# A change to a kernel

A Trainium2 kernel in raw Bass for eight cores. Each change is traced through the code before it is run; then its result is given, and at the end why.

## The inputs

From the reference program:

~~~python
D_MODEL = 1024
BATCH = 32
SEQ = 2048
DEPTH = 1
HEAD_DIM = 64
N_HEADS = D_MODEL // HEAD_DIM
N_HEADS_NA = N_HEADS // 2
N_HEADS_DIL = N_HEADS - N_HEADS_NA
GRID_W = 64
NA_ROWS_MAX = 8
NA_COLS = 16
DIL_PAIRS = ((128, 1), (512, 4), (2048, 16))
ROPE_THETA = 10000.0
N_GROUPS = 4
EXPERTS_PER_GROUP = 8
N_EXPERTS = N_GROUPS * EXPERTS_PER_GROUP
TOP_K_IN_GROUP = 2
D_EXPERT = 512
PLE_DIM = 256
EPS = 1e-6
NEG = -1e30
kernel_name = "hybrid_na_dilated_hiermoe_encoder"
def setup_inputs(seed: int = 0) -> dict:
    key = jax.random.key(seed)
    ks = jax.random.split(key, 23)
    f32 = jnp.float32
    D = D_MODEL
    na_w = N_HEADS_NA * HEAD_DIM
    dil_w = N_HEADS_DIL * HEAD_DIM
    def nrm(k, shape, sc):
        return sc * jax.random.normal(k, shape, f32)
    def gain(k, shape):
        return 1.0 + 0.05 * jax.random.normal(k, shape, f32)
    return {
        "x": nrm(ks[0], (BATCH, SEQ, D), 1.0),
        "p": nrm(ks[1], (DEPTH, BATCH, SEQ, PLE_DIM), 1.0),
        "g_attn": gain(ks[2], (DEPTH, D)),
        "w_qkv": nrm(ks[3], (DEPTH, D, 3 * D), D ** -0.5),
        "q_norm_na": gain(ks[4], (DEPTH, HEAD_DIM)),
        "k_norm_na": gain(ks[5], (DEPTH, HEAD_DIM)),
        "rpb_na": nrm(ks[6], (DEPTH, N_HEADS_NA, 2 * NA_ROWS_MAX - 1, 2 * NA_COLS - 1), 0.5),
        "q_norm_dil": gain(ks[7], (DEPTH, HEAD_DIM)),
        "k_norm_dil": gain(ks[8], (DEPTH, HEAD_DIM)),
        "g_out_na": gain(ks[9], (DEPTH, na_w)),
        "g_out_dil": gain(ks[10], (DEPTH, dil_w)),
        "w_o": nrm(ks[11], (DEPTH, D, D), D ** -0.5),
        "g_ffn": gain(ks[12], (DEPTH, D)),
        "w_router_group": nrm(ks[13], (DEPTH, D, N_GROUPS), D ** -0.5),
        "b_router_group": nrm(ks[14], (DEPTH, N_GROUPS), 0.01),
        "w_router_expert": nrm(ks[15], (DEPTH, N_GROUPS, D, EXPERTS_PER_GROUP), D ** -0.5),
        "b_router_expert": nrm(ks[16], (DEPTH, N_GROUPS, EXPERTS_PER_GROUP), 0.01),
        "w_exp_gate": nrm(ks[17], (DEPTH, N_EXPERTS, D, D_EXPERT), D ** -0.5),
        "w_exp_up": nrm(ks[18], (DEPTH, N_EXPERTS, D, D_EXPERT), D ** -0.5),
        "w_exp_down": nrm(ks[19], (DEPTH, N_EXPERTS, D_EXPERT, D), D_EXPERT ** -0.5),
        "g_ple": gain(ks[20], (DEPTH, D)),
        "w_ple_gate": nrm(ks[21], (DEPTH, D, D), D ** -0.5),
        "w_ple_proj": nrm(ks[22], (DEPTH, PLE_DIM, D), PLE_DIM ** -0.5),
    }
~~~

## The kernel

This version passes the check below. Parts that the changes do not touch are left out, as marked.

~~~python
import contextlib
import numpy as np
import concourse.bass as bass
import concourse.mybir as mybir
from concourse.bass_utils import run_bass_kernel_spmd
F32 = mybir.dt.float32
BF16 = mybir.dt.bfloat16
U8 = mybir.dt.uint8
I32 = mybir.dt.int32
ALU = mybir.AluOpType
AF = mybir.ActivationFunctionType
AX = mybir.AxisListType
S = 2048
D = 1024
NCH = 16
NCORES = 8
EPS = 1e-6
SEM_EPOCH = 12000
class Buf:
    __slots__ = ("name", "last_w", "readers", "excl")
    def __init__(self, name="", excl=False):
        self.name = name
        self.last_w = None
        self.readers = []
        self.excl = excl
# ... lines 26 to 52 left out
def _pop(h):
    top, x = h[0], h.pop()
# ... lines 55 to 69 left out
class Prog:
# ... lines 71 to 74 left out
        self.insts = []
        self.dsems = []
        self.last = {}
# ... lines 78 to 89 left out
    def op(self, eng, fn, reads=(), writes=(), dsem=None, indep=False, extra=()):
        ins = Inst(eng, fn, dsem is not None, dsem)
        deps = {}
        xr = [b for b in reads if b.excl]
        if xr:
            writes = list(writes) + xr
        if indep:
            reads_d, writes_d = (), ()
        else:
            reads_d, writes_d = reads, writes
        for b in reads_d:
            if b.last_w is not None:
                deps[id(b.last_w)] = b.last_w
        for b in writes_d:
            if b.last_w is not None:
                deps[id(b.last_w)] = b.last_w
            for r in b.readers:
                deps[id(r)] = r
        if eng in self.bar_pending:
            self.bar_pending.discard(eng)
            for d in self.bar_deps:
                if d.is_dma or d.eng != eng:
                    deps[id(d)] = d
        for d in extra:
            deps[id(d)] = d
        for d in deps.values():
            if d is ins:
                continue
            ins.odeps.append(d)
            if d.eng == "pe" and eng == "pe" and not d.is_dma and dsem is None:
                continue
            ins.deps.append(d)
            d.need_inc = True
        for b in reads:
            b.readers.append(ins)
        for b in writes:
            b.last_w = ins
            b.readers = []
        self.insts.append(ins)
        if ins.is_dma:
            if not dsem.free:
                self.dmas_since.append(ins)
        else:
            self.last[eng] = ins
        return ins
    def reorder(self, i0):
# ... lines 136 to 141 left out
        for i, x in enumerate(seg):
            if x.is_dma and x.dsem.group:
                grp.setdefault(id(x.dsem), set()).add(i)
        for i, x in enumerate(seg):
            pre = {pos[id(d)] for d in x.odeps if id(d) in pos}
            for d in x.odeps:
                if d.is_dma and d.dsem.group and not d.dsem.free:
                    pre |= grp.get(id(d.dsem), set())
# ... lines 150 to 153 left out
            if x.is_dma:
                if id(x.dsem) in lastd:
                    pre.add(lastd[id(x.dsem)])
                lastd[id(x.dsem)] = i
# ... lines 158 to 160 left out
        base = {"pe": (0.25, 0.0), "act": (0.4, 0.0), "dve": (0.4, 0.0), "pool": (0.4, 0.0), "sp": (0.35, 0.0)}
# ... lines 162 to 211 left out
    def emit(self, stack, final_wait=()):
# ... lines 213 to 236 left out
        for ins in self.insts:
            e = self.E[ins.eng]
            need = {}
            for d in ins.deps:
                key = d.sem
# ... lines 242 to 262 left out
        self.t = stack.enter_context(nc.sbuf_tensor("arena", [128, nbytes], U8))
        self.n = nbytes
        self.top = 0
        self.peak = 0
    def alloc(self, shape, dtype):
        isz = 2 if dtype == BF16 else 4
        n = int(np.prod(shape))
        size = (n * isz + 63) // 64 * 64
        off = self.top
        self.last_off = off
        self.top += size
        self.peak = max(self.peak, self.top)
        assert self.top <= self.n, f"SBUF arena overflow {self.top} > {self.n}"
        ap = self.t[:, off:off + n * isz].bitcast(dtype)
        if len(shape) == 2:
            ap = ap.rearrange("p (a b) -> p a b", a=shape[0])
        elif len(shape) == 3:
            ap = ap.rearrange("p (a b c) -> p a b c", a=shape[0], b=shape[1])
        return ap
def _rope_tables():
    half = 32
# ... lines 284 to 326 left out
def _na_bias_gather_index():
# ... lines 328 to 334 left out
    ri = np.clip(2 * dl + kr - qr + 7, 0, 14) + 0 * c
# ... lines 336 to 347 left out
NE_X = 32
NT_MAX = 256
NWB = 5
QEND = 0.88
def build_program(nseq=4):
    nc = bass.Bass("TRN2", target_bir_lowering=False)
    def din(name, shape):
        return nc.dram_tensor(name, list(shape), F32, kind="ExternalInput").ap()
    x = din("x", [nseq, S, D])
    pin = din("p", [nseq, S, 256])
# ... lines 358 to 371 left out
    c_cos = din("c_cos", [S, 32])
    c_sin = din("c_sin", [S, 32])
# ... lines 374 to 381 left out
    out = nc.dram_tensor("out", [nseq, S, D], F32, kind="ExternalOutput").ap()
    NTOK = nseq * S
# ... lines 384 to 386 left out
    NT = 2 * NTOK // 128 + NE_X
    dXM = nc.dram_tensor("dXM", [NTOK, D], F32).ap()
    dH = nc.dram_tensor("dH", [NTOK, D], BF16).ap()
    dPerm = nc.dram_tensor("dPerm", [NE_X * CAP + 4096, 2], I32).ap()
    dW = [nc.dram_tensor(f"dW{i}", [NE_X, 128, 2048], BF16).ap() for i in range(6)]
    dY = nc.dram_tensor("dY", [2 * NTOK + NE_X * 256, D], F32).ap()
    dHT = nc.dram_tensor("dHT", [NCH, 128, D], BF16).ap()
    dV = nc.dram_tensor("dV", [NCH, 128, 384], BF16).ap()
# ... lines 395 to 397 left out
    dRp = nc.dram_tensor("dRp", [NCH, 128, 256], F32).ap()
    dTbl = nc.dram_tensor("dTbl", [2 * 128, 4], I32).ap()
    P = Prog(nc)
    stack = contextlib.ExitStack()
    ARN = 212736
    ar = Arena(nc, stack, ARN)
    AR0 = nc.sbuf_base - ARN
    ps = [stack.enter_context(nc.psum_tensor(f"ps{i}", [128, 512], F32))[:, :] for i in range(8)]
    bPS = [Buf(f"ps{i}", excl=True) for i in range(8)]
    def op(eng, fn, r=(), w=(), dsem=None, indep=False, extra=(), cost=None):
        x = P.op(eng, fn, r, w, dsem, indep, extra)
        x.cost = cost
        return x
# ... lines 411 to 429 left out
    def ts(eng, o, a, s1, s2, op0, op1, r, w):
        c = 0.25 if eng == "pool" else 0.12 + 0.00062 * fe(o)
        if s2 is None:
# ... lines 433 to 438 left out
    def cp(eng, o, i, r, w):
        if eng == "act":
            op("act", lambda e: e.copy(out=o, in_=i), r, w, cost=0.17 + 0.00083 * fe(o))
        else:
            op(eng, lambda e: e.tensor_copy(out=o, in_=i), r, w, cost=0.14 + 0.00107 * fe(o))
# ... lines 444 to 466 left out
    run = ar.alloc([5, NE_X], F32)
    persist_top = ar.top
# ... lines 469 to 479 left out
    gat, got = (ar.alloc([8], F32) for _ in range(2))
    setup_top = ar.top
    OT = [None, ar.alloc([4, S], BF16)]
    v23_top = ar.top
    V23 = [ar.alloc([NCH, 384], BF16) for _ in range(2)]
    dead_off = ar.top
# ... lines 486 to 502 stand in the diff
    hTf = ar.alloc([8, 512], F32)
    Lg = ar.alloc([4, 36], F32)
    LgT = ar.alloc([512], F32)
    rtmp = ar.alloc([10, 4, 8], F32)
    rA = [ar.alloc([4, NE_X], F32) for _ in range(2)]
    rO = ar.alloc([4, NE_X], BF16)
    rk = [ar.alloc([4, NE_X], F32) for _ in range(2)]
    assert ar.top <= dead_off
    ar.top = mainA_top
    bC, bTri, bC2 = Buf("consts"), Buf("tri"), Buf("consts2")
    bWp, bWo = Buf("wp"), Buf("wo")
    bQK = [[Buf(f"qk{i}_{c}") for c in range(NCH)] for i in range(2)]
    bV = [[Buf(f"v{i}_{c}") for c in range(NCH)] for i in range(2)]
    bV23 = [Buf("v2"), Buf("v3")]
    bHT = [Buf() for _ in range(3)]
    bE = [Buf() for _ in range(3)]
    bPm = [Buf() for _ in range(6)]
    bEB = [Buf(), Buf()]
    bNf, bQb, bRp, bS8, bRb, bHt = ([Buf(), Buf()] for _ in range(6))
    bBt, bSqT, bJ, bL, bRt = (Buf() for _ in range(5))
    bHTf = [Buf() for _ in range(4)]
    bLT = Buf()
    bXT = [Buf() for _ in range(3)]
    bCol = [Buf() for _ in range(6)]
    bOT = [[[Buf() for _ in range(4)] for _ in range(4)] for _ in range(2)]
# ... lines 528 to 530 left out
    bDW, bDH, bPerm = Buf("dW"), Buf("dH"), Buf("perm")
    bDHs = [Buf(), Buf()]
    bXM = [Buf() for _ in range(NCK)]
    bDHT = [Buf() for _ in range(NCH)]
    bDV = [Buf() for _ in range(NCH)]
# ... lines 536 to 548 left out
    sHl = [P.dma_sem(f"hl{i}") for i in range(3)]
# ... lines 550 to 557 left out
    sWi = [P.dma_sem(f"wi{i}", free=True) for i in range(NWB)]
    sSet = [P.dma_sem(f"set{i}") for i in range(8)]
# ... lines 560 to 572 left out
    cp("dve", ident_b, ident_f, [bC], [bC2])
    ts("dve", gain_na[:, 0:256], gain_na[:, 0:256], 0.125, None, ALU.mult, None, [bC], [bC2])
    ts("dve", run[:, 0, :], crow[:, 0:32], float(CAP), None, ALU.mult, None, [bC], [bRun])
    for i in range(2):
        for z in (64, 256):
            op("pool", lambda e, i=i, z=z: e.memset(VT[i][:, :, z:z + 64], 1.0), [], bV[i])
    ncast = [0]
    def cast_part():
        n = ncast[0]
        if n >= 6 * NE_X:
            return
        ncast[0] += 1
        e, m = n // 6, n % 6
        src = (w_eg, w_eu, w_ed)[m // 2][e, :, 2048 * (m % 2):2048 * (m % 2) + 2048]
        op("pool", lambda en: en.dma_start(out=dW[m][e], in_=src), [], [bDW], sCast, True, (P.last["act"],))
# ... lines 588 to 591 left out
    def setup_steps():
        st = []
        ar.top = setup_top
        wf = [ar.alloc([4, 768], F32) for _ in range(2)]
        wb = ar.alloc([8, 768], BF16)
        XB = bV23 + [b for r in bOT[1] for b in r]
        qk1 = QKT[1].rearrange("p a t -> p (a t)")
        cs = qk1[:, 6144:8192].bitcast(F32).rearrange("p (a c j) -> p a c j", a=2, c=NCH)
        gd = sqT.rearrange("p a t -> p (a t)")[:, 0:512].bitcast(F32)
        tb = ar.alloc([NCH, 4, 64], F32).rearrange("p c (m t) j -> p c m t j", m=2)
        assert ar.top <= setup_end
# ... lines 603 to 619 left out
        def rp():
            for t in range(2):
                for m in range(2):
                    for h in range(2):
# ... lines 624 to 628 left out
                        stt(o, cs[:, m], sc, g.unsqueeze(1).to_broadcast([128, NCH, 32]), ALU.mult, ALU.mult,
# ... lines 630 to 656 left out
        ar.top = setup_top
# ... lines 658 to 681 left out
    QA, QB, M0, M1 = 4, 5, 6, 7
    SB = [0, 1]
# ... lines 684 to 686 left out
    def load_wo(g):
        dma("sp", Wo.rearrange("p k n -> p (k n)"), dWo[g], [bDWo[g]], [bWo], sWo_)
    def qkv_steps(s, p, par):
        is_na = p < 2
# ... lines 691 to 729 left out
        def post2(c):
            i = c % 2
            tt("dve", nf[i].rearrange("p (h d) -> p h d", h=8), ps[QA].rearrange("p (h d) -> p h d", h=8),
               s8[i].unsqueeze(2).to_broadcast([128, 8, 64]), ALU.mult, [bPS[QA], bS8[i]], [bNf[i]])
            if is_na:
                tt("dve", qb[i], nf[i], gain_na, ALU.mult, [bNf[i]] + CONST, [bQb[i]])
            else:
                for t in range(2):
                    v = nf[i][:, 256 * t:256 * t + 256].rearrange("p (h u j) -> p h u j", h=4, u=2)
                    b = Bt[:, 256 * t:256 * t + 256].rearrange("p (h u j) -> p h u j", h=4, u=2)
                    for u in range(2):
                        sg = rope[i][:, 1, t, 32 * u:32 * u + 32].unsqueeze(1).to_broadcast([128, 4, 32])
                        tt("dve", b[:, :, u, :], v[:, :, 1 - u, :], sg, ALU.mult, [bNf[i], bRp[i]], [bBt])
                    v4 = nf[i][:, 256 * t:256 * t + 256].rearrange("p (h j) -> p h j", h=4)
                    cg = rope[i][:, 0, t, :].unsqueeze(1).to_broadcast([128, 4, 64])
                    tt("dve", v4, v4, cg, ALU.mult, [bNf[i], bRp[i]], [bNf[i]])
                tt("dve", qb[i], nf[i], Bt, ALU.add, [bNf[i], bBt], [bQb[i]])
        def tr_(c):
            i = c % 2
            pt = ps[QB].bitcast(BF16)[:, 512:1024]
            for j in range(4):
                tr(pt[:, j * 128:(j + 1) * 128], qb[i][:, j * 128:(j + 1) * 128], ident_b, [bQb[i]] + CONST, [bPS[QB]])
            cp("act", QKT[par][:, :, c * 128:(c + 1) * 128], pt.rearrange("p (a t) -> p a t", a=4),
               [bPS[QB]], [bQK[par][c]])
        st = []
# ... lines 755 to 758 left out
        if not is_na:
            st.append(lambda: rload(0))
        for c in range(NCH + 1):
            if c < NCH:
                if p == 0:
                    if c + 2 < NCH:
                        st.append(lambda c=c: xload(c + 2))
                    if c + 1 < NCH:
                        st.append(lambda c=c: norm(c + 1))
                elif c + 2 < NCH:
                    st.append(lambda c=c: hload(c + 2))
                if not is_na and c + 1 < NCH:
# ... lines 771 to 775 left out
            if c < NCH:
                st.append(lambda c=c: post2(c))
        return st
    def v_lhsT(base, c, hl):
        a = base[:, c, :]
        o = 192 * (hl // 2) + 64 * (hl % 2)
        return a[:, o:o + 128]
    def units(p, hl, half):
        groups = []
        if p < 2:
            tiles, touched = [], set()
            for kc in range(NCH):
                for qc in range(8 * half, 8 * half + 8):
# ... lines 789 to 791 left out
            for g0 in range(0, len(tiles), 4):
                g = tiles[g0:g0 + 4]
                its, ms = [], []
                for j, (kc, qc, t) in enumerate(g):
                    if its and its[-1]["kc"] == kc and its[-1]["q"] + its[-1]["n"] == 128 * qc:
                        its[-1]["n"] += 128
                    else:
                        its.append(dict(kc=kc, q=128 * qc, n=128, c0=128 * j))
# ... lines 800 to 803 left out
                for it in its:
                    it["outs"] = []
                    qs = it["q"] - 1024 * half
                    for i in range(it["n"] // 128):
# ... lines 808 to 810 left out
                        o = it["outs"]
# ... lines 812 to 816 left out
                groups.append((its, ms))
# ... lines 818 to 823 left out
        for r in range(16):
            raw.append(dict(pat=2, r=r, kt=0, a=64 * half, b=64 * half + 64, st=16))
        p2 = []
        for r in range(4):
            for kt in range(4):
                a, b = win(kt, 256 * half, 256 * half + 256, 512)
# ... lines 830 to 832 left out
        for kt in range(16):
            a, b = win(kt, 1024 * half, 1024 * half + 1024, 2048)
            if a < b:
                p1.append(dict(pat=0, r=0, kt=kt, a=a, b=b, st=1))
        if half == 1:
# ... lines 838 to 850 left out
        for g in groups:
            ms = []
            for it in g:
# ... lines 854 to 858 left out
                it["outs"] = []
                L = 512 // it["st"]
                base = (1024 // it["st"]) * half
                a, b = it["a"] - base, it["b"] - base
                b0 = a
                while a < b:
                    e = min(b, (a // L + 1) * L)
                    it["outs"].append((a // L, (a % L) * it["st"] + it["r"], it["st"], e - a, it["c0"] + a - b0))
# ... lines 867 to 873 stand in the diff
        allq = bQK[par]
        gctr = attn_ctr
        def eb_load(hl):
            h8 = 4 * (p % 2) + hl
            dma("sp", EB[hl % 2].rearrange("p t f -> p (t f)"), dEB[h8], [bDEB[h8]], [bEB[hl % 2]], sEBl[hl % 2])
        def mk_s(g, n, hl):
            its, ms = g
            pair, sub = hl // 2, hl % 2
            rows = slice(64 * sub, 64 * sub + 64)
            kT = QKT[par][rows, 2 + pair, :]
            qT = QKT[par][rows, pair, :]
            def go():
                bk = SB[n % 2]
                width = 0
                for it in its:
                    o = ps[bk][:, it["c0"]:it["c0"] + it["n"]]
                    if is_na:
                        lk = kT[:, 128 * it["kc"]:128 * it["kc"] + 128]
                        rq = qT[:, it["q"]:it["q"] + it["n"]]
                        rd = [allq[it["kc"]]] + [allq[it["q"] // 128 + i] for i in range(it["n"] // 128)]
                    else:
                        f = it["st"]
                        k3 = kT.rearrange("p (i f) -> p f i", f=f)[:, it["r"], :]
                        q3 = qT.rearrange("p (i f) -> p f i", f=f)[:, it["r"], :]
                        lk = k3[:, 128 * it["kt"]:128 * it["kt"] + 128]
                        rq = q3[:, it["a"]:it["b"]]
                        rd = allq if f > 1 else [allq[it["kt"]]] + [allq[i] for i in range(it["a"] // 128, (it["b"] + 127) // 128)]
                    mm(o, lk, rq, True, True, rd, [bPS[bk]])
                    width = it["c0"] + it["n"]
                e_ = Eb[n % 3]
                act(e_[:, 0:width], ps[bk][:, 0:width], AF.Exp, [bPS[bk]], [bE[n % 3]])
                pm = Pb[n % 6]
                for m in ms:
                    if is_na:
                        c0, ln, t0 = m
                        tt("dve", pm[:, c0:c0 + 128 * ln].rearrange("p (t f) -> p t f", f=128),
                           e_[:, c0:c0 + 128 * ln].rearrange("p (t f) -> p t f", f=128), EB[hl % 2][:, t0:t0 + ln, :],
                           ALU.mult, [bE[n % 3], bEB[hl % 2]], [bPm[n % 6]])
                    else:
                        c0, ln, x0, w = m
                        mk = Mx[:, x0:x0 + w]
                        if ln == 1:
                            tt("dve", pm[:, c0:c0 + w], e_[:, c0:c0 + w], mk, ALU.mult, [bE[n % 3], bTri], [bPm[n % 6]])
                        else:
                            tt("dve", pm[:, c0:c0 + ln * w].rearrange("p (t f) -> p t f", f=w),
                               e_[:, c0:c0 + ln * w].rearrange("p (t f) -> p t f", f=w),
                               mk.unsqueeze(1).to_broadcast([128, ln, w]), ALU.mult, [bE[n % 3], bTri], [bPm[n % 6]])
            return go
        def mk_pv(g, n, hl, seen, left):
            its, _ = g
            def go():
                pm = Pb[n % 6]
                for it in its:
                    if is_na:
                        lv, rv = v_lhsT(VT[par], it["kc"], hl), bV[par][it["kc"]]
                    elif it["pat"] == 0:
                        lv, rv = v_lhsT(VT[par], it["kt"], hl), bV[par][it["kt"]]
                    else:
                        vi = it["pat"] - 1
                        lv = v_lhsT(V23[vi], 4 * it["r"] + it["kt"] if vi == 0 else it["r"], hl)
                        rv = bV23[vi]
                    for (bk, o0, f, n_, c0) in it["outs"]:
                        b = OB[bk]
                        if f == 1:
                            o = ps[b][:, o0:o0 + n_]
                        else:
                            o = ps[b].rearrange("p (i f) -> p f i", f=f)[:, o0 % f, o0 // f:o0 // f + n_]
                        left[bk] -= 1
                        mm(o, lv, pm[:, c0:c0 + n_], bk not in seen, left[bk] == 0, [bPm[n % 6], rv], [bPS[b]])
                        seen.add(bk)
            return go
        def mk_fin(hl, half):
            pair, sub = hl // 2, hl % 2
            gp = 2 * (p % 2) + pair
            def go():
                for bk in range(2):
                    b = OB[bk]
                    ro = slice(64 * sub, 64 * sub + 64)
                    rdn = slice(64 - 64 * sub, 128 - 64 * sub)
                    q4 = 2 * half + bk
                    r_ = rb[bk]
                    act(r_[ro, :], ps[b][rdn, :], AF.Ln, [bPS[b]], [bRb[bk]])
                    act(r_[ro, :], r_[ro, :], AF.Exp, [bRb[bk]], [bRb[bk]], scale=-1.0)
                    tt("dve", OT[group][ro, gp, 512 * q4:512 * q4 + 512], ps[b][ro, :], r_[ro, :], ALU.mult,
                       [bPS[b], bRb[bk]], [bOT[group][gp][q4]])
# ... lines 959 to 983 stand in the diff
            if events[i][0] != cur:
                st.append([])
                cur = events[i][0]
            st[-1].append(events[i][2])
        return [lambda l=l: [f() for f in l] for l in st]
    attn_ctr = [0]
    def v23_load():
        for vi, f in ((0, 4), (1, 16)):
            if vi == 0:
                for kt in range(4):
                    src = dV[4 * kt:4 * kt + 4].rearrange("c p n -> (c p) n").rearrange("(p r) n -> p r n", r=4)
                    dst = V23[0].rearrange("p (r k) n -> p k r n", k=4)[:, kt]
                    dma("sp", dst, src, bDV, [bV23[0], *bHTf, bL, bRt, bLT], sV23[0])
# ... lines 997 to 1010 stand in the diff
                for pr in range(4):
                    mm(ps[sb][:, c4:c4 + 1], sqT[:, pr, 128 * c4:128 * c4 + 128], ones_b[:, 0:1], pr == 0, pr == 3,
                       [bSqT] + CONST, [bPS[sb]])
            act(col[2], ps[sb][:, 0:4], AF.Ln, [bPS[sb]] + CONST, [bCol[2]], scale=1.0 / 512, bias=epsc)
            act(col[2], col[2], AF.Exp, [bCol[2]], [bCol[2]], scale=-0.5)
# ... lines 1016 to 1022 stand in the diff
                xs = X[:, 512 * db:512 * db + 512]
                stt(xs, ps[m], col[2][:, c % 4:c % 4 + 1], xs, ALU.mult, ALU.add, [bPS[m], bCol[2], bXT[c % 3]], [bXT[c % 3]])
            dma("sp", dst[c], X, [bXT[c % 3]], [bXM[s * NCH + c]], sXs[c % 3])
        def ffn_a(c):
            i = c % 2
            X = XT[c % 3]
            cl = col[3 + i][:, 0:1]
            act(junk, X, AF.Square, [bXT[c % 3]], [bJ, bCol[3 + i]], accum_out=cl)
            rsqrt(cl, 1, bCol[3 + i], 1.0 / D)
            stt(htmp[i], X, cl, g_ffn_bc, ALU.mult, ALU.mult, [bXT[c % 3], bCol[3 + i]] + CONST, [bHt[i]])
# ... lines 1033 to 1039 stand in the diff
                   [bHt[i]] + CONST, [bPS[m]])
            q, o = c % 4, slice((c % 4) * 128, (c % 4) * 128 + 128)
            cp("act", hTf[:, 0:4, o], ps[b0].rearrange("p (k t) -> p k t", k=4), [bPS[b0]], [bHTf[q]])
# ... lines 1043 to 1049 stand in the diff
            for t in range(4):
                tr(ps[b0 + 1][:, 36 * t:36 * t + 36], LgT[0:36, 128 * t:128 * t + 128], ident_f[0:36, 0:36],
                   [bLT] + CONST, [bPS[b0 + 1]])
            tt("dve", Lg, ps[b0 + 1][:, 0:144].rearrange("p (t j) -> p t j", j=36),
               brow.unsqueeze(1).to_broadcast([128, 4, 36]), ALU.add, [bPS[b0 + 1]] + CONST, [bL])
        for c in chunks:
            if c == chunks[0]:
                st.append(lambda c=c: (load(c), load(c + 1)))
            if c % 4 == 0:
                st.append(lambda c=c: stat(c // 4))
            st.append(lambda c=c: ((load(c + 2) if c + 2 <= chunks[-1] else None), wo(c)))
            if g == 1:
                st.append(lambda c=c: ffn_a(c))
                st.append(lambda c=c: ffn_b(c))
                if c % 4 == 3:
                    st.append(lambda c=c: ffn_c(c))
                    st.append(lambda c=c: route(s * 4 + c // 4))
        return st
    def route(G):
        R = [rtmp[:, i, :, :] for i in range(10)]
        rd = [bL, bRt] + CONST
        wr = [bRt]
        L = Lg
        def b3(ap2, n):
            return ap2.unsqueeze(2).to_broadcast([128, 4, n])
        def one_first(o, v, m, n):
            tt("dve", o, v, b3(m, n), ALU.is_equal, rd, wr)
            t = R[9][:, :, 0:n]
            tt("dve", t, o, crow[:, 256:256 + n].unsqueeze(1).to_broadcast([128, 4, n]), ALU.mult, rd, wr)
# ... lines 1079 to 1118 left out
        c0 = 4 * G
        w1 = tokw[:, 0, c0:c0 + 4, 1].bitcast(F32)
        wrw = wr + [bWts[G]]
# ... lines 1122 to 1124 left out
        tt("dve", w2, e21, w1, ALU.mult, rd + [bWts[G]], wrw)
        for g in range(4):
            gb = b3(goh[:, :, g], 8)
            tt("dve", rA[0][:, :, 8 * g:8 * g + 8], oh1, gb, ALU.mult, rd, wr)
            tt("dve", rA[1][:, :, 8 * g:8 * g + 8], oh2, gb, ALU.mult, rd, wr)
        tt("dve", rO, rA[0], rA[1], ALU.add, rd, wr)
        Of = rO.rearrange("p c e -> p (c e)")
        mm(ps[M1][:, 0:128], tri, Of, True, True, rd + [bTri], [bPS[M1]])
        mm(ps[M1][:, 128:256], ones_b, Of, True, True, rd, [bPS[M1]])
        tot = ps[M1][:, 128:256].rearrange("p (c e) -> p c e", e=NE_X)
        for c in range(4):
            tt("dve", run[:, c + 1, :], run[:, c, :], tot[:, c, :], ALU.add, [bRun, bPS[M1]], [bRun])
        tt("dve", rk[0], ps[M1][:, 0:128].rearrange("p (c e) -> p c e", e=NE_X), run[:, 0:4, :], ALU.add,
           [bRun, bPS[M1]], wr)
        for k in range(2):
            tt("dve", rk[1], rk[0], rA[k], ALU.mult, rd, wr)
            red(posE[:, k, c0:c0 + 4], rk[1], ALU.add, rd, [bPos])
        cp("dve", posI[:, :, c0:c0 + 4], posE[:, :, c0:c0 + 4], [bPos], [bPosS[G]])
        cp("dve", run[:, 0, :], run[:, 4, :], [bRun], [bRun])
        for k in range(2):
            for c in range(4):
                cc = c0 + c
                op("pool", lambda e, k=k, cc=cc: e.indirect_dma_start(
                    out=dPerm[:, :], out_offset=bass.IndirectOffsetOnAxis(ap=posI[:, k, cc:cc + 1], axis=0),
                    in_=tokw[:, k, cc, :], in_offset=None), [bPosS[G], bWts[G]] + CONST, [], sSc, False,
                   (stmp["zero"],))
    def merge(streams):
        prog = []
        for i, (l, a, b) in enumerate(streams):
            for j in range(len(l)):
                prog.append((a + (b - a) * (j + 0.5) / len(l), i, j))
        for _, i, j in sorted(prog):
            streams[i][0][j]()
# ... lines 1158 to 1164 left out
    def setup_phase():
# ... lines 1166 to 1169 left out
        cnt = ar.alloc([NE_X], F32)
        T = ar.alloc([NE_X], F32)
        big = ar.alloc([NE_X, RPE], F32)
        stt(cnt, eid, -float(CAP), run[:, 0, :], ALU.mult, ALU.add, rd, wr)
        tt("dve", big, cnt.unsqueeze(2).to_broadcast([128, NE_X, RPE]),
           crow[:, 32:32 + RPE].unsqueeze(1).to_broadcast([128, NE_X, RPE]), ALU.is_gt, rd, wr)
        red(T, big, ALU.add, rd, wr)
        ts("dve", T, T, 1.0, None, ALU.max, None, rd, wr)
        E = [ar.alloc([NE_X], F32) for _ in range(2)]
        cp("dve", E[0], T, rd, wr)
        cur = 0
        for sh in (1, 2, 4, 8, 16):
            a, b = E[cur], E[1 - cur]
            cp("dve", b[:, 0:sh], a[:, 0:sh], rd, wr)
# ... lines 1184 to 1188 left out
        cmp = ar.alloc([2, NE_X], F32)
        cmpm = ar.alloc([2, NE_X], F32)
        tmp = ar.alloc([2, NE_X], F32)
# ... lines 1192 to 1194 left out
        Eb = Ec.unsqueeze(1).to_broadcast([128, 2, NE_X])
        tt("dve", cmp, jc.unsqueeze(2).to_broadcast([128, 2, NE_X]), Eb, ALU.is_ge, rd, wr)
        tt("dve", cmpm, jm.unsqueeze(2).to_broadcast([128, 2, NE_X]), Eb, ALU.is_ge, rd, wr)
        def lookup(o, c3, rowvec):
            tt("dve", tmp, c3, rowvec.unsqueeze(1).to_broadcast([128, 2, NE_X]), ALU.mult, rd, wr)
            red(o, tmp, ALU.add, rd, wr)
        ej, ejm, it, row, tf = (ar.alloc([2], F32) for _ in range(5))
# ... lines 1202 to 1209 left out
        cp("dve", rowI, row, rd, [bRow])
# ... lines 1211 to 1213 left out
        scat = [i for i in P.insts if i.dsem is sSc]
# ... lines 1215 to 1228 left out
        ts("dve", tb[:, :, 1], tf, float(NWB - 1), None, ALU.add, None, rd, wr)
        lookup(tf, cmp, crow[:, 192:224])
        ts("dve", tb[:, :, 2], tf, 2048.0 * (NWB - 1), None, ALU.add, None, rd, wr)
        lookup(tf, cmp, crow[:, 224:256])
        cp("dve", tb[:, :, 3], tf, rd, wr)
        cp("dve", tbi, tb, rd, wr)
# ... lines 1235 to 1237 left out
        for k in range(2):
# ... lines 1239 to 1242 left out
            cp("dve", pf[0:n, 0, :], pg[k][0:n, :, 0], [bpg[k]], [rt])
            cp("dve", pf[0:n, 1, :], pg[k][0:n, :, 1].bitcast(F32), [bpg[k]], [rt])
# ... lines 1245 to 1247 left out
            cp("dve", dstI[:, 128 * k:128 * k + n], tk, [bPS[2 * k]], [bPermI])
# ... lines 1249 to 1254 left out
            cp("dve", permI[:, 128 * k:128 * k + n], g1[:, 0:n], [rt], [bPermI])
            cp("dve", slotw[:, 128 * k:128 * k + n], ps[2 * k + 1][:, 0:n], [bPS[2 * k + 1]], [bPermI])
        return Bv
    def own(name, a, b):
        ar.alloc([a, b], BF16)
        t = nc.alloc_sbuf_tensor_at(name, [128, a * b], BF16, offset=AR0 + ar.last_off)
        return t[:, :].rearrange("p (a b) -> p a b", a=a)
    def expert_phase(W, bW0, mid):
# ... lines 1263 to 1281 left out
        def t_(j):
# ... lines 1283 to 1285 left out
            cp("act", hGT[j % 2], pT.rearrange("p (k t) -> p k t", k=8), [bPS[0]], [bHt[j % 2]])
# ... lines 1287 to 1299 left out
        def wmm(o, lhsT, j, k, st, sp, r, w, extra=()):
            def fn(e):
                if j not in regs:
                    for jo in list(regs):
# ... lines 1304 to 1306 left out
                    v = nc.values_load(tblI[0:1, 4 * j + 3:4 * j + 4], engines=[e.engine], min_val=0,
                                       max_val=2048 * (NWB - 1), skip_runtime_bounds_check_because=WHY)
                    regs[j] = (v, temps("PE", i0, nc.next_id(), True))
                i0 = nc.next_id()
                bi = e.matmul(o, lhsT=lhsT, rhs=W[k // 4][:, bass.ds(regs[j][0] + (k % 4) * 512, 512)], start=st, stop=sp)
                made = temps("PE", i0, nc.next_id(), False)
                free(e, made[-1:])
                regs[j][1].extend(made[:-1])
# ... lines 1315 to 1321 stand in the diff
            h = hGT[j % 2]
            for k in range(8):
                wmm(ps[pg][:, :], h[:, k, :], j, k, k == 0, k == 7, [bHt[j % 2], bTbl], [bPS[pg]], ex)
                ex = ()
            for k in range(8):
                wmm(ps[pu][:, :], h[:, k, :], j, 8 + k, k == 0, k == 7, [bHt[j % 2]], [bPS[pu]])
            act(sl[j % 2], ps[pg][:, :], AF.Silu, [bPS[pg]], [bSl[j % 2]])
            stt(av[j % 2], ps[pu][:, :], slotw[:, j:j + 1], sl[j % 2], ALU.mult, ALU.mult,
                [bPS[pu], bSl[j % 2], bPermI], [bAv[j % 2]])
        def ta(j):
# ... lines 1332 to 1334 left out
            cp("act", aT[j % 2], pA[:, 0:512].rearrange("p (k t) -> p k t", k=4), [bPS[1]], [bAt[j % 2]])
        def dn(j):
            y = Yt[j % 3]
            for db in range(2):
                b = 6 + db
                for f in range(4):
                    ex = ()
                    if db == 0 and f == 0 and j - (NWB - 1) in wdma[1]:
                        ex = (wdma[1][j - (NWB - 1)],)
                    dlast[j] = wmm(ps[b][:, :], aT[j % 2][:, f, :], j, 16 + 2 * f + db, f == 0, f == 3,
                                   [bAt[j % 2]], [bPS[b]], ex)
                cp("dve", y[:, db * 512:(db + 1) * 512], ps[b][:, :], [bPS[b]], [bYt[j % 3]])
            scatter(dY[:, :], y, dstI[:, j:j + 1], [bYt[j % 3], bPermI], [bYd[j % 3]], sY[j % 3])
        def wload(j):
            st = {}
            for m in range(6):
                def fn(e, m=m):
                    i0 = nc.next_id()
                    if m == 0:
                        st["v"] = [nc.values_load(tblI[0:1, 4 * j + i:4 * j + i + 1], engines=[e.engine], min_val=0,
                                                  max_val=mx, skip_runtime_bounds_check_because=WHY)
                                   for i, mx in ((0, 1), (1, 31), (2, 2048 * (NWB - 1)))]
                        st["t"] = []
                    v = st["v"]
                    bi = e.dma_start(out=W[m][:, bass.ds(v[2], 2048)],
                                     in_=dW[m][bass.ds(v[1], 1), :, :].rearrange("o p f -> (o p) f"), cond=v[0])
# ... lines 1361 to 1383 left out
    def final_phase(Wpg, Wpp, bWp):
# ... lines 1385 to 1425 left out
        def hrow(c):
            cp("act", h3[c % 2], XM[c % NX], [bXl[c % NX]], [bH3[c % 2]])
        def trans(c):
# ... lines 1429 to 1432 left out
            cp("act", h3T[n], pt.rearrange("p (k t) -> p k t", k=8), [bPS[n]], [bH3T[n]])
# ... lines 1434 to 1437 left out
            cp("act", pTb[n], p2[:, 0:256].rearrange("p (k t) -> p k t", k=2), [bPS[2 + n]], [bPTb[n]])
        def gate(c, db):
            n = c % 2
            pg, pp = 4 + db, 6 + db
            for k in range(2):
                mm(ps[pp][:, :], pTb[n][:, k, :], Wpp[:, k, db * 512:(db + 1) * 512], k == 0, k == 1,
                   [bPTb[n], bWp], [bPS[pp]])
            for k in range(8):
                mm(ps[pg][:, :], h3T[n][:, k, :], Wpg[:, k, db * 512:(db + 1) * 512], k == 0, k == 7,
                   [bH3T[n], bWp], [bPS[pg]])
        def outp(c, db):
            o = ost[c % 3]
            cs = slice(db * 512, (db + 1) * 512)
            act(sg[db], ps[4 + db][:, :], AF.Sigmoid, [bPS[4 + db], bSq[c % 4]], [bSg[db]], scale=sq[c % 4])
            tt("dve", sg[db], ps[6 + db][:, :], sg[db], ALU.mult, [bPS[6 + db], bSg[db]], [bSg[db]])
            tt("dve", o[:, cs], sg[db], XM[c % NX][:, cs], ALU.add, [bSg[db], bXl[c % NX]], [bOs[c % 3]])
# ... lines 1454 to 1481 left out
    cp("dve", tokw[:, 0, :, 0], tokF, [bXT[0]], [bC2])
    ts("dve", tokw[:, 1, :, 0], tokF, float(NTOK), None, ALU.add, None, [bXT[0]], [bC2])
    setup, late = setup_steps()
    iS = len(P.insts)
    merge([(qkv_steps(0, 0, 0), 0.0, 1.0), (setup, 0.0, 0.95)])
    P.reorder(iS)
    P.barrier()
# ... lines 1489 to 1500 stand in the diff
                q.append(lambda t=t: load_wp((t + 2) % 4))
            streams.append((q, 0.0, QEND))
        if p == 2:
            load_wo(0)
            streams.append((wo_steps(s, 0, list(range(16))), 0.0, 0.95))
        elif p < 2 and s > 0:
            if p == 0:
                load_wo(1)
# ... lines 1509 to 1536 stand in the diff
    permI = ar.alloc([256], I32)
    dstI = ar.alloc([256], I32)
    slotw = ar.alloc([256], F32)
    tblI = ar.alloc([NT_MAX * 4], I32)
    g_bc3 = ar.alloc([D], F32)
    Wpg = ar.alloc([8, D], BF16)
    Wpp = ar.alloc([2, D], BF16)
    bWp = Buf("wple")
    bG3 = Buf("g3")
    mark_c = ar.top
# ... lines 1547 to 1553 left out
    def mid(j):
        if j == 3:
            dma("pool", Wpp, w_pp.rearrange("(k p) n -> p k n", p=128), [], [bWp], sWp, True)
# ... lines 1557 to 1560 left out
        if 0 <= k < 8 and (j - 11) % 4 == 0:
            ts("dve", Wpg[:, k, :], wpt[k % 2], gpl[:, k:k + 1], None, ALU.mult, None, [bWt[k % 2], bGp], [bWp])
    expert_phase(W6, bW0, mid)
    assert ar.top <= dead_off
    P.barrier()
    ar.top = mark_c
    iC = len(P.insts)
    final_phase(Wpg, Wpp, bWp)
    P.reorder(iC)
    fw = finals
    P.emit(stack, final_wait=fw)
    build_program.info = dict(ninst=len(P.insts), nwait=P.nwait, nsem=P.nsem, sbuf_peak=ar.peak)
    return nc
def _host_inputs(inp, nseq_per_core, ncores):
    f32 = lambda a: np.ascontiguousarray(np.asarray(a, dtype=np.float32))
    cos, sin = _rope_tables()
    ri, ci = _na_bias_gather_index()
    rpb = np.asarray(inp["rpb_na"], dtype=np.float32)[0]
    biasg = rpb[:, ri, ci].reshape(8, 128, 7 * 128)
# ... lines 1580 to 1601 left out
    cpz[:, :, 0] = (2 * nseq_per_core * S + 128 * (np.arange(128) // 4))[:, None] + np.arange(128)[None, :]
    cp2 = np.zeros((128, 32, 2), np.float32)
    cp2[:, :, 0] = 2 * nseq_per_core * S + 4096 + np.arange(4096).reshape(128, 32)
# ... lines 1605 to 1614 left out
    crow[0, 128:160] = step(lambda e: min(e + NWB - 1, 31))
    crow[0, 160:192] = step(lambda e: 1.0 if e <= 32 - NWB else 0.0)
    crow[0, 192:224] = step(lambda e: 2048 * ((e + NWB - 1) % NWB))
    crow[0, 224:256] = step(lambda e: 2048 * (e % NWB))
# ... lines 1619 to 1665 left out
def kernel(**inputs):
    B = np.asarray(inputs["x"]).shape[0]
    nseq = B // NCORES
    nc = build_program(nseq=nseq)
    maps = _host_inputs(inputs, nseq, NCORES)
    res = run_bass_kernel_spmd(nc, maps, core_ids=list(range(NCORES)))
    outs = [np.asarray(r["out"], dtype=np.float32) for r in res.results]
    return np.concatenate(outs, axis=0)
~~~

## The check

Each version is built for the chip and then run in the instruction-level simulator with its race detector on. The run must end, and the outputs must be finite and agree with the reference within bounds. A version can fail by a data race, a semaphore race, a deadlock, NaN or inf, wrong values, a read of memory that it has not written, or a refusal by the build. The simulator fills memory that was never written with NaN and refuses most reads of bytes that still belong to an earlier tile.

## Change 1, to the kernel above

~~~diff
--- before.py
+++ after.py
@@ -486,17 +486,19 @@
     OT[0] = ar.alloc([4, S], BF16)
     setup_end = ar.top
     Wp = ar.alloc([8, 768], BF16)
-    QKT = [ar.alloc([4, S], BF16) for _ in range(2)]
-    VT = [ar.alloc([NCH, 384], BF16) for _ in range(2)]
+    QKT, VT = [ar.alloc([4, S], BF16)], [ar.alloc([NCH, 384], BF16)]
     hT = [ar.alloc([8, 128], BF16) for _ in range(3)]
-    Eb = [ar.alloc([512], BF16) for _ in range(3)]
-    Pb = [ar.alloc([512], BF16) for _ in range(6)]
     EB = [ar.alloc([NT_NA, 128], BF16) for _ in range(2)]
     nf = [ar.alloc([512], F32) for _ in range(2)]
     Bt = ar.alloc([512], F32)
     qb = [ar.alloc([512], BF16) for _ in range(2)]
     rope = [ar.alloc([2, 2, 64], F32) for _ in range(2)]
     s8 = [ar.alloc([8], F32) for _ in range(2)]
+    late_off = ar.top
+    QKT.append(ar.alloc([4, S], BF16))
+    VT.append(ar.alloc([NCH, 384], BF16))
+    Eb = [ar.alloc([512], BF16) for _ in range(3)]
+    Pb = [ar.alloc([512], BF16) for _ in range(6)]
     rb = [ar.alloc([512], F32) for _ in range(2)]
     mainA_top = ar.top
     ar.top = v23_top
@@ -867,7 +869,7 @@
                     a = e
             res.append((g, ms))
         return res
-    def attn_steps(s, p, par):
+    def attn_steps(s, p, par, by_half=False):
         group = p // 2
         is_na = p < 2
         st = []
@@ -959,25 +961,25 @@
             return go
         events = []
         base = 0
-        for hl in range(4):
-            for half in range(2):
-                gs = units(p, hl, half)
-                ng = len(gs)
-                left = {0: 0, 1: 0}
-                for its, _ in gs:
-                    for it in its:
-                        for o in it["outs"]:
-                            left[o[0]] += 1
-                seen = set()
-                if is_na and half == 0:
-                    events.append((base - 8, 0, lambda hl=hl: eb_load(hl)))
-                for i, g in enumerate(gs):
-                    n = gctr[0]
-                    gctr[0] += 1
-                    events.append((base + i, 1, mk_s(g, n, hl)))
-                    events.append((base + 4 + (i * (ng - 2)) // ng, 2, mk_pv(g, n, hl, seen, left)))
-                events.append((base + 4 + ((ng - 1) * (ng - 2)) // ng, 3, mk_fin(hl, half)))
-                base += ng
+        for hl, half in ([(h, f) for f in range(2) for h in range(4)] if by_half else
+                         [(h, f) for h in range(4) for f in range(2)]):
+            gs = units(p, hl, half)
+            ng = len(gs)
+            left = {0: 0, 1: 0}
+            for its, _ in gs:
+                for it in its:
+                    for o in it["outs"]:
+                        left[o[0]] += 1
+            seen = set()
+            if is_na and half == 0:
+                events.append((base - 8, 0, lambda hl=hl: eb_load(hl)))
+            for i, g in enumerate(gs):
+                n = gctr[0]
+                gctr[0] += 1
+                events.append((base + i, 1, mk_s(g, n, hl)))
+                events.append((base + 4 + (i * (ng - 2)) // ng, 2, mk_pv(g, n, hl, seen, left)))
+            events.append((base + 4 + ((ng - 1) * (ng - 2)) // ng, 3, mk_fin(hl, half)))
+            base += ng
         order = sorted(range(len(events)), key=lambda i: (events[i][0], events[i][1], i))
         cur = None
         for i in order:
@@ -997,14 +999,14 @@
             else:
                 src = dV.rearrange("c p n -> (c p) n").rearrange("(p r) n -> p r n", r=16)
                 dma("sp", V23[1], src, bDV, [bV23[1], *bHTf, bL, bRt, bLT], sV23[1])
-    def wo_steps(s, g, chunks, tail=False):
+    def wo_steps(s, g, chunks, tail=0):
         st = []
         src = x[s].rearrange("(c p) d -> c p d", p=128) if g == 0 else dXM[s * S:(s + 1) * S].rearrange("(c p) d -> c p d", p=128)
         dst = dXM[s * S:(s + 1) * S].rearrange("(c p) d -> c p d", p=128)
         def load(c):
             dma("sp", XT[c % 3], src[c], [bXM[s * NCH + c]] if g else [], [bXT[c % 3]], sXl_[c % 3])
         def stat(q4):
-            sb = SB[0] if tail else M0
+            sb = SB[0] if tail == 2 else M0
             for pr in range(4):
                 act(sqT[:, pr, :], OT[g][:, pr, 512 * q4:512 * q4 + 512], AF.Square, [bOT[g][pr][q4]], [bSqT])
             for c4 in range(4):
@@ -1016,7 +1018,7 @@
         def wo(c):
             X = XT[c % 3]
             for db in range(2):
-                m = (2 * (c % 2) + db) if tail else M0 + db
+                m = (2 * (c % 2) + db) if tail == 2 else M0 + db
                 for pr in range(4):
                     mm(ps[m], OT[g][:, pr, 128 * c:128 * c + 128], Wo[:, pr, 512 * db:512 * db + 512], pr == 0, pr == 3,
                        [bOT[g][pr][c // 4], bWo], [bPS[m]])
@@ -1033,7 +1035,7 @@
             dma("pool", dH[s * S + c * 128:s * S + (c + 1) * 128, :], htmp[i], [bHt[i]], [bDHs[i]], sDh[i])
         def ffn_b(c):
             i = c % 2
-            b0 = (QA + 2 * i) if tail else M0
+            b0 = (QA + 2 * i) if tail == 2 else (QA if tail else M0)
             for k in range(8):
                 m = b0 + k // 4
                 tr(ps[m][:, (k % 4) * 128:(k % 4 + 1) * 128], htmp[i][:, k * 128:(k + 1) * 128], ident_f,
@@ -1043,7 +1045,7 @@
             cp("dve", hTf[:, 4:8, o], ps[b0 + 1].rearrange("p (k t) -> p k t", k=4), [bPS[b0 + 1]], [bHTf[q]])
         def ffn_c(c):
             i = c % 2
-            b0 = (QA + 2 * i) if tail else M0
+            b0 = (QA + 2 * i) if tail == 2 else (QA if tail else M0)
             for k in range(8):
                 mm(ps[b0][0:36, :], Wr[:, k, :], hTf[:, k, :], k == 0, k == 7, bHTf + CONST, [bPS[b0]])
             cp("act", LgT[0:36, :], ps[b0][0:36, :], [bPS[b0]], [bLT])
@@ -1315,7 +1317,7 @@
                 return bi
             return op("pe", fn, r, w, None, False, extra)
         def gu(j):
-            ex = [bW0[6 * j + 5]] if j < NWB else []
+            ex = [max((bW0[j, m] for m in range(6)), key=P.insts.index)] if j < NWB else []
             if j - (NWB - 1) in wdma[0]:
                 ex.append(wdma[0][j - (NWB - 1)])
             pg, pu = 2 + j % 2, 4 + j % 2
@@ -1489,12 +1491,33 @@
     iA = len(P.insts)
     load_wp(1)
     nslot = 4 * nseq
+    W6 = [nc.alloc_sbuf_tensor_at(f"wx{m}", [128, NWB * 2048], BF16, offset=AR0 + dead_off + NWB * 4096 * m)
+          for m in range(6)]
+    assert dead_off + NWB * 24576 <= ARN
+    par1 = (nslot - 1) % 2
+    assert par1 == 1
+    dead = [[bWp] + bQK[0] + bV[0] + bHT + bEB + bNf + [bBt] + bQb + bRp + bS8, bQK[1] + bV[1] + bE + bPm + bRb]
+    for i in range(4):
+        dead[0] += bOT[0][i]
+    pieces = [(e, m) for e in range(NWB) for m in range(6)]
+    early = [q for q in pieces if dead_off + NWB * 4096 * q[1] + 4096 * q[0] + 4096 <= late_off]
+    pieces = early + [q for q in pieces if q not in early]
+    bW0 = {}
+    def prefill():
+        e, m = pieces[len(bW0)]
+        dd = {}
+        for b in dead[0] + ([] if (e, m) in early else dead[1]):
+            for d in ([b.last_w] if b.last_w is not None else []) + b.readers:
+                dd[id(d)] = d
+        bW0[e, m] = op("sp", lambda en: en.dma_start(out=W6[m][:, 2048 * e:2048 * e + 2048], in_=dW[m][e]),
+                       [bDW], [Buf()], sWi[e], False, list(dd.values()) + [P.last["act"]])
     for t in range(nslot):
         s, p = t // 4, t % 4
         streams = []
         if p >= 2:
             v23_load()
-        streams.append((attn_steps(s, p, t % 2), 0.0, 1.0))
+        last = t == nslot - 1
+        streams.append((attn_steps(s, p, t % 2, last), 0.0, 1.0))
         if t + 1 < nslot:
             q = qkv_steps((t + 1) // 4, (t + 1) % 4, (t + 1) % 2)
             if t + 2 < nslot:
@@ -1509,28 +1532,16 @@
             streams.append((wo_steps(s - 1, 1, list(range(8 * p, 8 * p + 8))), 0.0, 0.95))
         if t == 0:
             streams.append((late, 0.0, 0.6))
+        if last:
+            while ncast[0] < 6 * NE_X:
+                cast_part()
+            load_wo(1)
+            streams.append((wo_steps(s, 1, list(range(8)), 1), 0.52, 1.0))
+            streams.append(([prefill] * len(early), 0.3, 1.0))
         ncp = -(-6 * NE_X // (nslot - 1))
         streams.append(([cast_part] * ncp, 0.0, 1.0))
         merge(streams)
-    while ncast[0] < 6 * NE_X:
-        cast_part()
-    load_wo(1)
-    dead = [bWp] + bQK[0] + bQK[1] + bV[0] + bV[1] + bHT + bE + bPm + bEB + bNf + [bBt] + bQb + bRp + bS8 + bRb
-    for i in range(4):
-        dead += bOT[0][i]
-    dd = {}
-    for b in dead:
-        for d in ([b.last_w] if b.last_w is not None else []) + b.readers:
-            dd[id(d)] = d
-    W6 = [nc.alloc_sbuf_tensor_at(f"wx{m}", [128, NWB * 2048], BF16, offset=AR0 + dead_off + NWB * 4096 * m)
-          for m in range(6)]
-    assert dead_off + NWB * 24576 <= ARN
-    bW0 = []
-    def prefill():
-        e, m = len(bW0) // 6, len(bW0) % 6
-        bW0.append(op("sp", lambda en: en.dma_start(out=W6[m][:, 2048 * e:2048 * e + 2048], in_=dW[m][e]),
-                      [bDW], [Buf()], sWi[e], False, list(dd.values()) + [P.last["act"]]))
-    merge([(wo_steps(nseq - 1, 1, list(range(16)), True), 0.0, 1.0), ([prefill] * (6 * NWB), 0.0, 0.9)])
+    merge([(wo_steps(nseq - 1, 1, list(range(8, 16)), 2), 0.0, 1.0), ([prefill] * (6 * NWB - len(bW0)), 0.0, 0.8)])
     P.reorder(iA)
     P.barrier()
     ar.top = persist_top
~~~

### Trace

1. The diff in order.
 - Layout: `QKT[1]`, `VT[1]`, `Eb`, `Pb` move behind a new mark `late_off`, with `rb` after them.
 - `attn_steps`: new `by_half` flag, which changes the nesting of `hl` and `half`.
 - `wo_steps`: `tail` is now 0, 1 or 2. It selects banks in `stat`, `wo`, `ffn_b`, `ffn_c`.
 - `gu`: waits on the last of the six `bW0[j, m]`.
 - Main: `W6` and `prefill` move before the slot loop; pieces are split into `early` and the rest, with two dead lists.
 - Last slot: casts, `load_wo(1)`, `wo_steps(s, 1, 0..7, 1)` over 0.52 to 1.0, and early prefills over 0.3 to 1.0.
 - Tail: chunks 8 to 15 with `tail=2`, and the remaining prefills.

2. Layout sizes. The same tiles are allocated, so `mainA_top` is unchanged. Up to `late_off` the bytes past `dead_off` are OT[0] 16384, Wp 12288, QKT[0] 16384, VT[0] 12288, hT 6144, EB 512*NT_NA, nf 4096, Bt 2048, qb 2048, rope 2048, s8 128: 73856 plus EB. The setup alias `cs` goes through `QKT[1]` by name and moves along with it. No growth.

3. Are the early prefill targets dead in the last slot? With nslot even, t = nslot-1 has parity 1, which uses `QKT[1]`, `VT[1]`, `Eb`, `Pb`, `rb`. All of those lie beyond `late_off`, and `early` only takes pieces that end at or before it. OT[0], read by `wo_steps(s, 0, ...)` at p == 2, comes earlier in program order; its readers are in `dead[0]`. EB is unused for p = 3. No qkv stream exists, as `t + 1 < nslot` is false. `dd` is built when each piece is issued, and `dead[0]` gives both last writers and readers. Closed.

4. Does `gu(j)` wait for enough? Pieces for one e share `sWi[e]`. The old code waited on the sixth; the new one takes the latest in `P.insts`, and `reorder` chains DMAs that share a semaphore through `lastd`. How `emit` turns that into a value is left out. The choice of the last increment is consistent with step 3's out-of-order pieces.

5. Bank choice for `tail=1`. `stat` and `wo` use M0, M1 (6, 7); `ffn_b` and `ffn_c` use QA, QB (4, 5); `route` uses M1. Scores use `SB = [0, 1]`. The qkv stream that owned 4 and 5 is absent. Every PSUM Buf is `excl`, so each read is also a write for dependencies. For `OB` the line is left out, but the Buf would order a shared bank. Closed.

6. Is OT[1] complete for chunks 0 to 7 by 0.52? With `by_half` the order is half 0 for heads 0 to 3, then half 1. `mk_fin(hl, 0)` writes q4 0 and 1, while `stat(0)` and `stat(1)` read those. The head-3 half-0 finish falls near the middle of the stream. The exact group counts rest on omitted lines; with half 1 at least as long as half 0, the finish is emitted before the first `stat`, at about 0.53. No failure can be shown here.

7. The SBUF scratch of the FFN part: who else owns its bytes? After `mainA_top` the layout does `ar.top = v23_top` and then allocates `hTf` [8, 512] F32 = 16384 bytes, followed by `Lg`, `LgT`, `rtmp`, `rA` and so on. At `v23_top` also sits `V23`, two tiles of 16*384*2 = 12288 bytes. So `hTf` covers all of `V23[0]` and the first 4096 bytes of `V23[1]`, and the next tiles cover more of `V23[1]`. In the old code g = 1 work ran only at p < 2 or after the last slot, when no pattern-1 or pattern-2 product was pending.

8. Is V23 live in the last slot? p = 3, so `v23_load()` fills it at slot start. In `mk_pv` patterns 1 and 2 take `lv = v_lhsT(V23[vi], ...)`. For half 1, `units` appends `pat=2` for all 16 r, and the `p2` list for r 0..3 and kt. So all four heads of half 1, in the second half of the attention stream, read V23.

9. When does `hTf` get written? The added stream for c = 0 runs load, stat, wo, ffn_a, ffn_b. Its length is 1 + 2 + 8*3 + 2*2 = 31 steps, so step 4, `ffn_b(0)`, falls at 0.52 + 0.48*4.5/31, about 0.59. That is inside head 0 of half 1, with heads 1 to 3 still to come. Chunk 0 writes 512 bytes at each 2048-byte step: columns of `V23[0]`, and of `V23[1]` for k 6 and 7. Chunks 1 to 3 fill the rest. `ffn_c(3)` and `route` then write the following tiles.

10. Does a dependency order these? The write is `cp("act", hTf[:, 0:4, o], ..., [bPS[b0]], [bHTf[q]])`, with a DVE twin for 4:8. Neither names `bV23`. The PV matmul reads `[bPm[n % 6], rv]` with `rv = bV23[vi]`, which does not name `bHTf`. Only `v23_load` lists both, which makes `hTf` wait for the load and not for the readers. So the readers and the new write share bytes and no Buf.

11. Could other waits order them by accident? PVs before the `ffn_b` transposes on PE are ordered, since the copy waits on those transposes and the Trainium skill's TensorE page says matmuls complete in program order. A later PV waits for its `pm`, whose Exp and multiply were issued two to four groups earlier, so that wait can be met before the `hTf` copy runs. PVs in the following groups are therefore unordered against the ACT and DVE copies, and `P.reorder(iA)` is free to move them too. Even where ordered, a later PV reads fp32 bits of `hTf` as bf16 V, which gives garbage or NaN.

12. The tail with `tail=2` on chunks 8 to 15 runs after attention, with banks as before; `load(c + 2)` is bounded by `chunks[-1]`. Nothing further there.

13. Weighing: the overlap of `hTf` with `V23` in the last slot is certain on the printed lines, for every chunk 0 to 7. The first symptom is an unordered write by ACT or DVE against PE reads of the same SBUF bytes, seen by the race detector; NaN or wrong values from the overwritten V would follow otherwise. The forecast is a data race.

Verdict before the run: it fails with a data race (chance of passing: 4 in 100).

### Result

The version produced NaN or inf.

~~~text
NonfiniteError: arena has 31 nan elements, 0.189208984375%
~~~

## Trying a fix

Steps 7 to 10 found this. 31 of the message's elements at 0.1892% means 16384, the size of one [128, 128] V23 `lhsT`. Fp32 `hTf` read as bf16 has a random exponent in half its elements, so about 32 NaNs fit. The scratch needs bytes dead during half 1.

~~~diff
--- before.py
+++ after.py
@@ -503,12 +503,16 @@
     mainA_top = ar.top
     ar.top = v23_top
-    hTf = ar.alloc([8, 512], F32)
-    Lg = ar.alloc([4, 36], F32)
-    LgT = ar.alloc([512], F32)
-    rtmp = ar.alloc([10, 4, 8], F32)
-    rA = [ar.alloc([4, NE_X], F32) for _ in range(2)]
-    rO = ar.alloc([4, NE_X], BF16)
-    rk = [ar.alloc([4, NE_X], F32) for _ in range(2)]
+    def ffn_tiles(top):
+        ar.top = top
+        return (ar.alloc([8, 512], F32), ar.alloc([4, 36], F32), ar.alloc([512], F32), ar.alloc([10, 4, 8], F32),
+                [ar.alloc([4, NE_X], F32) for _ in range(2)], ar.alloc([4, NE_X], BF16),
+                [ar.alloc([4, NE_X], F32) for _ in range(2)])
+    main_tiles = ffn_tiles(v23_top)
     assert ar.top <= dead_off
+    scr_off = late_off - (ar.top - v23_top)
+    assert scr_off >= dead_off
+    last_tiles = ffn_tiles(scr_off)
+    assert ar.top <= late_off
+    hTf, Lg, LgT, rtmp, rA, rO, rk = main_tiles
     ar.top = mainA_top
     bC, bTri, bC2 = Buf("consts"), Buf("tri"), Buf("consts2")
@@ -1501,5 +1505,12 @@
         dead[0] += bOT[0][i]
     pieces = [(e, m) for e in range(NWB) for m in range(6)]
-    early = [q for q in pieces if dead_off + NWB * 4096 * q[1] + 4096 * q[0] + 4096 <= late_off]
+    early = [q for q in pieces if dead_off + NWB * 4096 * q[1] + 4096 * q[0] + 4096 <= scr_off]
+    bScr = [*bHTf, bL, bRt, bLT]
+    def users(bufs):
+        dd = {}
+        for b in bufs:
+            for d in ([b.last_w] if b.last_w is not None else []) + b.readers:
+                dd[id(d)] = d
+        return list(dd.values())
     pieces = early + [q for q in pieces if q not in early]
     bW0 = {}
@@ -1537,4 +1548,8 @@
                 cast_part()
             load_wo(1)
+            hTf, Lg, LgT, rtmp, rA, rO, rk = last_tiles
+            gone = users(dead[0])
+            for b in bScr:
+                b.readers += gone
             streams.append((wo_steps(s, 1, list(range(8)), 1), 0.52, 1.0))
             streams.append(([prefill] * len(early), 0.3, 1.0))
@@ -1542,4 +1557,11 @@
         streams.append(([cast_part] * ncp, 0.0, 1.0))
         merge(streams)
+    hold = Buf()
+    hold.readers = users(bScr)
+    dead[1].append(hold)
+    hTf, Lg, LgT, rtmp, rA, rO, rk = main_tiles
+    gone = users(bV23)
+    for b in bScr:
+        b.readers += gone
     merge([(wo_steps(nseq - 1, 1, list(range(8, 16)), 2), 0.0, 1.0), ([prefill] * (6 * NWB - len(bW0)), 0.0, 0.8)])
     P.reorder(iA)
~~~

The last slot's scratch takes 22592 bytes below `late_off`, where only `dead[0]` tiles lie; their users are added to the scratch Bufs, and `early` stops at `scr_off`. Later prefills wait for that scratch through `hold`. The tail returns to the V23 bytes after the product reads. No peak grows. Risks are a left-out line that binds a scratch name late, an unlisted user of the dead bytes, or a second fault behind the NaN, such as the order of `OT` writes. Chance of passing: 77 in 100.

The patched version passed the check.

The run confirms that separate scratch bytes remove the NaN; `hold` and the added `bV23` readers had no run of their own, and the patched version was not run on a chip. It cures the fault and keeps the early stream. It gives up the early prefills above `scr_off`, and orders some non-overlapping ones behind `hold`. The p == 0 `wo_steps(s - 1, 1, ...)` still writes `hTf` with no Buf for the earlier `V23` reads.

## Why change 1 failed

The deciding rule comes from the code: apart from `extra` and a pending barrier, `op` derives dependencies only from named Bufs, never from byte ranges. Before the change, g = 1 work stood at p < 2 or in a merge after the last slot, so no V23 product shared its merge. A chip would be harmed too: live V bytes are replaced.

The trace in hindsight. Steps 7 to 10 reach the real cause; step 13 ranks its symptoms wrongly. It says "The first symptom is an unordered write", resting on step 11: "PVs in the following groups are therefore unordered against the ACT and DVE copies." That holds at most for the few groups whose Exp and multiply were issued before the copies. A later group's Exp queues on ACT, and its mask multiply on DVE, behind those copies, in queues that the Trainium skill's PSUM page calls strict FIFO; its PV waits for that `pm`. Such reads come after the overwrite and still see wrong bytes, and step 9 had placed the copy near 0.59, with three half-1 heads to come. Working out the bf16 reading of fp32 low halves would have shown NaN to be almost sure there. Whether a race also exists in the short window was not run to a report.

The trace names no second fault, and the patched version met none that the check reports. Step 6 puts the first `stat` at about 0.53; as the second of 31 steps it falls at 0.52 + 0.48*1.5/31, about 0.54, which only helps that step's conclusion.

To carry over. When a stream is moved to run beside another, compare the byte ranges of its scratch with the other's live tiles, since aliases under different Bufs get no dependency. Where fp32 data lands on a live bf16 operand, count reads that come after the overwrite, because NaN may be reported before any race.
